# A change to a kernel

A Trainium2 kernel in Tile. Each change is traced through the code before it is run; then its result is given, and at the end why.

## The inputs

From the reference program:

~~~python
D_MODEL = 2048
BATCH = 1
SEQ = 256
DEPTH = 2
D_MIX = D_MODEL
GLA_HEADS = 4
GLA_DV = D_MIX // 2 // GLA_HEADS
GLA_DK = GLA_DV // 2
GLA_GATE_RANK = 16
GLA_TAU = 16.0
GLA_CHUNK = 64
RET_HEADS = 4
RET_DV = D_MIX // 2 // RET_HEADS
RET_DK = RET_DV
RET_CHUNK = 64
ROPE_BASE = 10000.0
D_FF = 4 * D_MODEL
EPS = 1e-6
MAX_POS_OFFSET = 1024
GLA_QK = GLA_HEADS * GLA_DK
GLA_V = GLA_HEADS * GLA_DV
RET_QK = RET_HEADS * RET_DK
RET_V = RET_HEADS * RET_DV
D_IN_PROJ = 2 * GLA_QK + 2 * GLA_V + GLA_GATE_RANK + 2 * RET_QK + 2 * RET_V
kernel_name = "hybrid_gla_retention_sqrelu"
_drawn_inputs = setup_inputs
def setup_inputs(seed: int = 0) -> dict:
    key = jax.random.key(seed)
    ks = jax.random.split(key, 16)
    f32 = jnp.float32
    x = jax.random.normal(ks[0], (BATCH, SEQ, D_MODEL), f32)
    offsets = jax.random.randint(ks[1], (BATCH, 1), 0, MAX_POS_OFFSET, dtype=jnp.int32)
    positions = offsets + jnp.arange(SEQ, dtype=jnp.int32)[None, :]
    def gain(k, n):
        return 1.0 + 0.02 * jax.random.normal(k, (DEPTH, n), f32)
    return {
        "x": x,
        "positions": positions,
        "attn_norm": gain(ks[2], D_MODEL),
        "w_in": jax.random.normal(ks[3], (DEPTH, D_MODEL, D_IN_PROJ), f32) * D_MODEL ** -0.5,
        "gla_gate_up": jax.random.normal(ks[4], (DEPTH, GLA_GATE_RANK, GLA_QK), f32) * GLA_GATE_RANK ** -0.5,
        "gla_gate_bias": 0.1 * jax.random.normal(ks[5], (DEPTH, GLA_QK), f32),
        "gla_out_norm": gain(ks[6], GLA_V),
        "ret_norm_gain": gain(ks[7], RET_V),
        "ret_norm_bias": 0.02 * jax.random.normal(ks[8], (DEPTH, RET_V), f32),
        "w_out": jax.random.normal(ks[9], (DEPTH, D_MIX, D_MODEL), f32) * D_MIX ** -0.5,
        "mlp_norm": gain(ks[10], D_MODEL),
        "w_up": jax.random.normal(ks[11], (DEPTH, D_MODEL, D_FF), f32) * D_MODEL ** -0.5,
        "w_down": jax.random.normal(ks[12], (DEPTH, D_FF, D_MODEL), f32) * D_FF ** -0.5,
        "final_norm": 1.0 + 0.02 * jax.random.normal(ks[13], (D_MODEL,), f32),
    }
def setup_inputs(seed=0):
    import zlib
    import numpy as np
    out = dict(_drawn_inputs(seed))
    spreads = {}
    factors = {'gla_out_norm': 16.832,
     'ret_norm_gain': 17.141,
     'ret_norm_bias': 17.105,
     'final_norm': 21.565,
     'mlp_norm': 4.134}
    for name, (base, spread) in spreads.items():
        noise = np.random.default_rng([zlib.crc32(name.encode()), seed]).standard_normal(out[name].shape)
        drawn = base * np.exp(spread * noise) if base else spread * noise
        out[name] = __import__('jax').numpy.asarray(drawn.astype(out[name].dtype))
    for name, factor in factors.items():
        out[name] = (out[name] * factor).astype(out[name].dtype)
    return out
~~~

## The kernel

This version passes the check below.

~~~python
from contextlib import ExitStack
import numpy as np
import concourse.bass as bass
import concourse.tile as tile
from concourse import mybir
from concourse._compat import with_exitstack
F32 = mybir.dt.float32
F32R = mybir.dt.float32r
I32 = mybir.dt.int32
AF = mybir.ActivationFunctionType
ALU = mybir.AluOpType
PSUM = bass.MemoryType.PSUM
P = 128
D = 2048
S = 256
DEPTH = 2
KT = D // P
NT = S // P
H = 4
DV = 256
GDK = 128
RANK = 16
CH = 64
DFF = 4 * D
FB = 16
NFB = DFF // P // FB
EPS = 1e-6
VS = DV + RANK
GLA_Q, GLA_K, GLA_V, GLA_G = 0, 512, 1024, 2048
GLA_R = 3072
RET_Q, RET_K, RET_V, RET_G = 3088, 4112, 5136, 6160
def w_in_plan():
    def v(g, h):
        return [("v", g, "v", h, (GLA_V if g == "g" else RET_V) + h * DV)]
    def gate(g, h):
        o = (GLA_G if g == "g" else RET_G) + h * DV
        return [("t", g, f"g{i}", h, o + i * P) for i in range(2)]
    def gla(h):
        return [("t", "g", "k0", h, GLA_K + h * GDK), ("t", "g", "q0", h, GLA_Q + h * GDK)]
    def ret(h):
        return [("t", "r", f"{n}{i}", h, o + h * DV + i * P) for n, o in (("k", RET_K), ("q", RET_Q))
                for i in range(2)]
    plan = gate("g", 0) + gate("g", 1) + v("g", 0) + gate("g", 2) + gla(0)
    plan += v("g", 1) + gla(1) + v("g", 2) + gla(2) + gate("g", 3) + v("g", 3) + gla(3)
    for h in range(2):
        plan += gate("r", h) + v("r", h) + ret(h)
    plan += v("r", 2) + ret(2) + v("r", 3) + ret(3) + gate("r", 2) + gate("r", 3)
    return plan
NFIRST = 4
C_DM, C_TRI, C_ID, C_MSK, C_ONE, C_N = 0, 1024, 1152, 1280, 1536, 1537
N_ATT, N_MLP, N_FIN, N_GLA, N_RG, N_RB, N_INV, N_N = 0, 32, 64, 80, 96, 112, 128, 129
TWO_PI = 2.0 * np.pi
PI1 = 6.28125
PI2 = float(np.float32(np.round((TWO_PI - PI1) * 2**21) / 2**21))
PI3 = float(np.float32(TWO_PI - PI1 - PI2))
PI_F = float(np.nextafter(np.float32(np.pi), np.float32(0)))
MAGIC = 12582912.0
def constants():
    c = np.zeros((P, C_N), np.float32)
    p = np.arange(P)[:, None]
    i = np.arange(S)[None, :]
    for h in range(H):
        lg = np.float64(np.log1p(-(np.float32(2.0) ** np.float32(-5 - h)), dtype=np.float32))
        m = np.where(i >= p, np.exp(lg * np.maximum(i - p, 0)), 0.0) / 16.0
        c[:, C_DM + h * S:C_DM + (h + 1) * S] = m
    j = np.arange(P)[None, :]
    c[:, C_TRI:C_TRI + P] = np.where((p <= j) & (p // CH == j // CH), 1.0 / 16.0, 0.0)
    c[:, C_ID:C_ID + P] = np.eye(P)
    c[:, C_ONE] = 1.0
    c[:, C_MSK:C_MSK + S] = i >= p
    return c
@with_exitstack
def hybrid_kernel(ctx: ExitStack, tc: tile.TileContext, xT, positions, w_first, w_in_t, w_in_v, w_in_v0,
                  w_out, w_up, w_down, gate_up, norms, consts, out):
    nc = tc.nc
    pool = lambda name, bufs, **kw: ctx.enter_context(tc.tile_pool(name=name, bufs=bufs, **kw))
    cp = pool("const", 1)
    rawp = pool("raw", 3)
    hip = pool("hi", 4)
    lop = pool("lo", 4)
    zp = pool("z", 33)
    tp = pool("tmp", 12)
    hp = pool("head", 14)
    mp = pool("mix", 2)
    sp = pool("small", 4)
    accp = pool("acc", 4, space=PSUM)
    mxp = pool("mx", 4, space=PSUM)
    V, A, G, T = nc.vector, nc.scalar, nc.gpsimd, nc.tensor
    x = cp.tile([P, KT, S], F32, name="x")
    cst = cp.tile([P, C_N], F32, name="cst")
    nrm = cp.tile([P, N_N], F32, name="nrm")
    nc.scalar.dma_start(out=nrm, in_=norms)
    pos = tp.tile([P, S], F32, tag="t", name="pos").bitcast(I32)
    nc.scalar.dma_start(out=pos, in_=positions.broadcast_to([P, S]))
    wup = cp.tile([RANK + 1, DEPTH, H * GDK], F32, name="wup")
    dm = lambda h: cst[:, C_DM + h * S:C_DM + (h + 1) * S]
    tri = cst[:, C_TRI:C_TRI + P]
    ident = cst[:, C_ID:C_ID + P]
    ones = cst[:, C_ONE:C_ONE + 1]
    msk = cst[:, C_MSK:C_MSK + S].bitcast(I32)
    def tmp(name):
        return tp.tile([P, S], F32, tag="t", name=name)
    def head(name, n=S):
        return hp.tile([P, S], F32, tag="h", name=name)[:, :n]
    def tt(out, a, b, op, e=None):
        return (e or V).tensor_tensor(out=out, in0=a, in1=b, op=op)
    def stt(out, a, s, b, op0, op1):
        return V.scalar_tensor_tensor(out=out, in0=a, scalar=s, in1=b, op0=op0, op1=op1)
    cos = cp.tile([P, S], F32, name="cos")
    sin = cp.tile([P, S], F32, name="sin")
    def rotary_angles():
        ang = tmp("ang")
        rnd = tmp("rnd")
        V.tensor_copy(out=ang, in_=pos)
        V.tensor_scalar(out=ang, in0=ang, scalar1=nrm[:, N_INV:N_INV + 1], scalar2=None, op0=ALU.mult)
        V.tensor_scalar(out=rnd, in0=ang, scalar1=1.0 / TWO_PI, scalar2=MAGIC, op0=ALU.mult, op1=ALU.add)
        V.tensor_scalar(out=rnd, in0=rnd, scalar1=MAGIC, scalar2=None, op0=ALU.subtract)
        for c in (PI1, PI2, PI3):
            stt(ang, rnd, -c, ang, ALU.mult, ALU.add)
        V.tensor_scalar(out=ang, in0=ang, scalar1=PI_F, scalar2=-PI_F, op0=ALU.min, op1=ALU.max)
        return ang
    def rotary_tables(ang):
        half_pi = cp.tile([P, 1], F32, name="half_pi")
        V.memset(half_pi, float(np.pi / 2))
        mag = tmp("mag")
        A.activation(out=mag, in_=ang, func=AF.Abs)
        A.activation(out=sin, in_=ang, func=AF.Sin)
        A.activation(out=cos, in_=mag, func=AF.Sin, bias=half_pi[:, 0:1], scale=-1.0)
        nc.scalar.preload_act_table_set("natural_log_exp_and_others")
    def load(src, n):
        raw = rawp.tile([P, 8 * VS], F32, tag="raw", name="raw")
        nc.sync.dma_start(out=raw[:, :n], in_=src)
        return raw[:, :n]
    def split(raw):
        n = raw.shape[1]
        hi = hip.tile([P, 4 * VS], F32R, tag="hi", name="hi")
        lo = lop.tile([P, 4 * VS], F32R, tag="lo", name="lo")
        A.copy(out=hi[:, :n], in_=raw)
        tt(lo[:, :n], raw, hi[:, :n].bitcast(F32), ALU.subtract)
        return hi, lo
    def mat(src, zs):
        acc = accp.tile([P, 512], F32, tag="acc", name="acc")
        raw = load(src, 2 * 8 * P)
        for u in range(2):
            hi, lo = split(raw[:, u * 8 * P:(u + 1) * 8 * P])
            for kk in range(8):
                k = 8 * u + kk
                ks = slice(kk * P, (kk + 1) * P)
                T.matmul(acc, hi[:, ks], zs[k], start=(k == 0), stop=False)
                T.matmul(acc[:, :S], lo[:, ks], zs[k][:, :S], start=False, stop=(k == KT - 1))
        return acc
    def total(acc):
        r = tmp("right")
        A.copy(out=r, in_=acc[:, S:])
        a = tmp("sum")
        tt(a, acc[:, :S], r, ALU.add)
        return a
    def ztile():
        return zp.tile([P, 2 * S], F32R, tag="z", name="z")
    def to_z(src):
        z = ztile()
        A.copy(out=z[:, :S], in_=src)
        tt(z[:, S:], src, z[:, :S].bitcast(F32), ALU.subtract)
        return z
    def rsqrt(v, n, y):
        t = sp.tile([P, 4], F32, tag="rs_t", name="rs_t")
        V.tensor_scalar(out=t[:, :n].bitcast(I32), in0=v.bitcast(I32), scalar1=1, scalar2=None,
                        op0=ALU.logical_shift_right)
        V.tensor_scalar(out=y[:, :n].bitcast(I32), in0=t[:, :n].bitcast(I32), scalar1=-1.0,
                        scalar2=float(0x5F3759DF), op0=ALU.mult, op1=ALU.add)
        for _ in range(3):
            tt(t[:, :n], y[:, :n], y[:, :n], ALU.mult)
            stt(t[:, :n], t[:, :n], -0.5, v, ALU.mult, ALU.mult)
            stt(y[:, :n], t[:, :n], 1.5, y[:, :n], ALU.add, ALU.mult)
    class Norm:
        def __init__(self, col):
            self.col, self.acc, self.z, self.R = col, None, [], None
        def scaled(self, k):
            g = nrm[:, self.col + k:self.col + k + 1]
            z = ztile()
            A.activation(out=z[:, :S], in_=x[:, k, :], func=AF.Copy, scale=g)
            stt(z[:, S:], x[:, k, :], g, z[:, :S].bitcast(F32), ALU.mult, ALU.subtract)
            self.z.append(z)
        def square(self, k):
            sq = tmp("sq")
            A.activation(out=sq, in_=x[:, k, :], func=AF.Square)
            if self.acc is None:
                self.acc = sq
            else:
                acc = tmp("sqacc")
                tt(acc, self.acc, sq, ALU.add)
                self.acc = acc
        def add(self, k):
            if self.col is not None:
                self.scaled(k)
            self.square(k)
        def scale(self):
            ps = mxp.tile([P, 512], F32, tag="mx", name="ps_r")
            n = self.acc.shape[1] // S
            for t in range(NT):
                for i in range(n):
                    c = i * S + t * P
                    T.matmul(ps[:, t:t + 1], self.acc[:, c:c + P], ones, start=(i == 0), stop=(i == n - 1))
            v = sp.tile([P, NT], F32, tag="rv", name="rv")
            V.tensor_scalar(out=v, in0=ps[:, :NT], scalar1=1.0 / D, scalar2=EPS, op0=ALU.mult, op1=ALU.add)
            r = cp.tile([P, NT], F32, tag="r_tok", name="r_tok", bufs=2)
            rsqrt(v, NT, r)
            self.r = r
        def spread(self):
            ps = mxp.tile([P, 512], F32, tag="mx", name="ps_R")
            for t in range(NT):
                T.matmul(ps[:, t * P:(t + 1) * P], self.r[:, t:t + 1].broadcast_to([P, P]), ident,
                         start=True, stop=True)
            R = cp.tile([P, S], F32, tag="R", name="R", bufs=2)
            A.copy(out=R, in_=ps[:, :S])
            self.R = R
    pending, now = [], [0]
    def after(n, fn, *args):
        pending.append((now[0] + n, fn, args))
    def step():
        now[0] += 1
        for p in [p for p in pending if p[0] <= now[0]]:
            pending.remove(p)
            p[1](*p[2])
    def add_squares(acc, sq):
        G.tensor_tensor(out=acc, in0=acc, in1=sq, op=ALU.add)
    s_sb = [(cp.tile([P, S], F32, name=f"s0_{i}"), cp.tile([P, P], F32, name=f"s1_{i}")) for i in range(2)]
    for a, b in s_sb:
        G.memset(a, 0.0)
        G.memset(b, 0.0)
    def load_x(a, b):
        nc.sync.dma_start(out=x[:, a:b, :], in_=xT[:, a:b, :])
    norm = Norm(N_ATT)
    first = [accp.tile([P, 512], F32, tag="acc", name="acc") for _ in range(NFIRST)]
    sqs = mp.tile([P, 4 * S], F32, tag="sqs", name="sqs", bufs=1)
    norm.acc = sqs
    load_x(0, 2)
    raws = [load(w_first[0], 8 * P)]
    load_x(2, 4)
    for i in range(8):
        if i + 1 < 8:
            raws.append(load(w_first[i + 1], 8 * P))
        if i % 2 == 1 and i < 7:
            load_x(2 * i + 2, 2 * i + 6)
        if i == 3:
            nc.scalar.dma_start(out=cst, in_=consts)
            nc.scalar.dma_start(out=wup, in_=gate_up)
        for k in (2 * i, 2 * i + 1):
            norm.scaled(k)
        hi, lo = split(raws[i])
        for kk in range(2):
            k = 2 * i + kk
            for m in range(NFIRST):
                ks = slice((kk * NFIRST + m) * P, (kk * NFIRST + m + 1) * P)
                T.matmul(first[m], hi[:, ks], norm.z[k], start=(k == 0), stop=False)
                T.matmul(first[m][:, :S], lo[:, ks], norm.z[k][:, :S], start=False, stop=(k == KT - 1))
        if i % 2 == 1:
            q = i // 2
            sq = sqs if q == 0 else mp.tile([P, 4 * S], F32, tag="sq4", name="sq4", bufs=1)
            A.activation(out=sq.rearrange("p (k s) -> p k s", k=4), in_=x[:, 4 * q:4 * q + 4, :], func=AF.Square)
            if q:
                add_squares(sqs, sq)
        if i == 1:
            ang = rotary_angles()
    rotary_tables(ang)
    ti = 0
    for l in range(DEPTH):
        z_att = norm.z
        mix = [None] * KT
        st = {}
        now[0] = 0
        cosR = mp.tile([P, S], F32, tag="cosR", name="cosR", bufs=1)
        sinR = mp.tile([P, S], F32, tag="sinR", name="sinR", bufs=1)
        late = []
        def with_R(fn, *args):
            if norm.R is None:
                late.append((fn, args))
            else:
                fn(*args)
        def spread():
            norm.spread()
            tt(cosR, cos, norm.R, ALU.mult)
            tt(sinR, sin, norm.R, ALU.mult)
            for fn, args in late:
                fn(*args)
        def values(g, h):
            n = VS if (g, h) == ("g", 0) else DV
            ps = [mxp.tile([P, 512], F32, tag="mx", name=f"ps_v{t}") for t in range(NT)]
            for half in range(2):
                if n == VS:
                    src = w_in_v0[l, half]
                else:
                    src = w_in_v[l, (h - 1) if g == "g" else (H - 1 + h), half]
                raw = load(src, 8 * n)
                for u in range(2):
                    hi, lo = split(raw[:, u * 4 * n:(u + 1) * 4 * n])
                    for kk in range(4):
                        k = 8 * half + 4 * u + kk
                        ks = slice(kk * n, (kk + 1) * n)
                        for t in range(NT):
                            zh = z_att[k][:, t * P:(t + 1) * P]
                            zl = z_att[k][:, S + t * P:S + (t + 1) * P]
                            T.matmul(ps[t][:, :n], zh, hi[:, ks], start=(k == 0), stop=False)
                            T.matmul(ps[t][:, :n], zh, lo[:, ks], start=False, stop=False)
                            T.matmul(ps[t][:, :n], zl, hi[:, ks], start=False, stop=(k == KT - 1))
                if half == 0:
                    step()
            if n == VS:
                gr = sp.tile([P, NT, RANK], F32, tag="gr", name="gr", bufs=1)
                for t in range(NT):
                    A.activation(out=gr[:, t, :], in_=ps[t][:, DV:VS], func=AF.Copy, scale=norm.r[:, t:t + 1])
                after(1, gates_t, gr)
            v = mp.tile([P, NT, DV], F32, tag="v", name="v", bufs=2)
            for t in range(NT):
                A.activation(out=v[:, t, :], in_=ps[t][:, :DV], func=AF.Copy, scale=norm.r[:, t:t + 1])
            st[g, h]["v"] = v
        def gates_t(gr):
            grT = head("grT")[:RANK + 1, :]
            V.memset(grT, 1.0)
            pt = mxp.tile([P, 512], F32, tag="mx", name="ps_gr")
            for t in range(NT):
                T.transpose(pt[:RANK, t * P:(t + 1) * P], gr[:, t, :], ident)
            V.tensor_copy(out=grT[:RANK, :], in_=pt[:RANK, :S])
            after(1, gates, grT)
        def gates(grT):
            la = []
            for t in range(NT):
                pz = mxp.tile([P, 512], F32, tag="mx", name="ps_z")
                T.matmul(pz, grT[:, t * P:(t + 1) * P], wup[:, l, :], start=True, stop=True)
                a = mp.tile([P, 512], F32, tag="la", name="la", bufs=2)
                for i in range(2):
                    cs = slice(i * S, (i + 1) * S)
                    e = tmp("ge")
                    A.activation(out=e, in_=pz[:, cs], func=AF.Abs)
                    A.activation(out=e, in_=e, func=AF.Exp, scale=-1.0)
                    A.activation(out=e, in_=e, func=AF.Ln, bias=1.0)
                    stt(a[:, cs], pz[:, cs], 0.0, e, ALU.min, ALU.subtract)
                la.append(a)
            st["la"] = la
        def silu_gate(g, h, a):
            gt = tmp("g")
            tt(gt, a, norm.R, ALU.mult)
            e = tmp("ge")
            A.activation(out=e, in_=gt, func=AF.Exp, scale=-1.0)
            V.tensor_scalar(out=e, in0=e, scalar1=1.0, scalar2=None, op0=ALU.add)
            V.reciprocal(out=e, in_=e)
            sg = head("sg")
            tt(sg, gt, e, ALU.mult)
            st[g, h]["sg"].append(sg)
        def gla_decay(h):
            pb = mxp.tile([P, 512], F32, tag="mx", name="ps_b")
            for t in range(NT):
                T.matmul(pb[:, t * P:(t + 1) * P], st["la"][t][:, h * GDK:(h + 1) * GDK], tri, start=True, stop=True)
            bl = sp.tile([P, 4], F32, tag="bl", name="bl")
            V.tensor_copy(out=bl, in_=pb[:, CH - 1:S:CH])
            eb = head("eb")
            enb = head("enb")
            et = head("et", 3 * CH)
            A.activation(out=eb, in_=pb[:, :S], func=AF.Exp)
            A.activation(out=enb, in_=pb[:, :S], func=AF.Exp, scale=-1.0)
            for c in range(3):
                A.activation(out=et[:, c * CH:(c + 1) * CH], in_=pb[:, c * CH:(c + 1) * CH], func=AF.Exp,
                             scale=-1.0, bias=bl[:, c:c + 1])
            st["g", h].update(eb=eb, enb=enb, et=et)
        def gla_k(h, a):
            d = st["g", h]
            kr = tmp("kr")
            tt(kr, a, norm.R, ALU.mult)
            d["kd"] = head("kd")
            d["kt"] = head("kt", 3 * CH)
            tt(d["kd"], kr, d["enb"], ALU.mult)
            tt(d["kt"], kr[:, :3 * CH], d["et"], ALU.mult)
        def gla_q(h, a):
            d = st["g", h]
            eb = d["eb"]
            qr = tmp("qr")
            tt(qr, a, norm.R, ALU.mult)
            qd = head("qd")
            stt(qd, qr, GDK ** -0.5, eb, ALU.mult, ALU.mult)
            qx = head("qx", 3 * CH)
            d1 = eb[:, 2 * CH - 1:2 * CH]
            d2 = eb[:, 3 * CH - 1:3 * CH]
            V.tensor_scalar(out=qx[:, :CH], in0=qd[:, 2 * CH:3 * CH], scalar1=d1, scalar2=None, op0=ALU.mult)
            V.tensor_scalar(out=qx[:, 2 * CH:], in0=qd[:, 3 * CH:], scalar1=d2, scalar2=None, op0=ALU.mult)
            V.tensor_scalar(out=qx[:, CH:2 * CH], in0=qx[:, 2 * CH:], scalar1=d1, scalar2=None, op0=ALU.mult)
            d.update(qd=qd, qx=qx)
        def gla_scores(h):
            d = st["g", h]
            kd, kt, qd, qx = d["kd"], d["kt"], d["qd"], d["qx"]
            ps = mxp.tile([P, 512], F32, tag="mx", name="ps_s")
            def mm(rows, cols, k, q):
                T.matmul(ps[rows, cols], k, q, start=True, stop=True)
            up, dn, c = slice(0, CH), slice(CH, P), lambda a, b: slice(a * CH, b * CH)
            mm(slice(0, P), c(0, 2), kd[:, :P], qd[:, :P])
            mm(up, c(1, 2), kt[:, c(0, 1)], qd[:, c(1, 2)])
            mm(up, c(2, 4), kt[:, c(0, 1)], qx[:, c(0, 2)])
            mm(dn, c(2, 3), kt[:, c(1, 2)], qd[:, c(2, 3)])
            mm(dn, c(3, 4), kt[:, c(1, 2)], qx[:, c(2, 3)])
            mm(slice(0, P), c(4, 6), kd[:, P:], qd[:, P:])
            mm(up, c(5, 6), kt[:, c(2, 3)], qd[:, c(3, 4)])
            s0, s1 = s_sb[h % 2]
            V.copy_predicated(out=s0, mask=msk, data=ps[:, :S])
            V.copy_predicated(out=s1, mask=msk[:, :P], data=ps[:, S:S + P])
            d["s"] = (s0, s1)
        def rotate(a, b):
            u, w = tmp("u"), tmp("w")
            o = [head("rot0"), head("rot1")]
            tt(o[0], a, cosR, ALU.mult)
            tt(u, b, sinR, ALU.mult)
            tt(o[0], o[0], u, ALU.subtract)
            tt(o[1], b, cosR, ALU.mult)
            tt(w, a, sinR, ALU.mult)
            tt(o[1], o[1], w, ALU.add)
            return o
        def ret_scores(h):
            d = st["r", h]
            k, q = d["k"], d["q"]
            ps = mxp.tile([P, 512], F32, tag="mx", name="ps_s")
            for i in range(2):
                T.matmul(ps[:, :S], k[i][:, :P], q[i], start=(i == 0), stop=(i == 1))
            for i in range(2):
                T.matmul(ps[:, S:S + P], k[i][:, P:], q[i][:, P:], start=(i == 0), stop=(i == 1))
            s0, s1 = head("s0"), head("s1", P)
            tt(s0, ps[:, :S], dm(h), ALU.mult)
            tt(s1, ps[:, S:S + P], dm(h)[:, :P], ALU.mult)
            d["s"] = (s0, s1)
        def head_out(g, h):
            d = st[g, h]
            (s0, s1), v = d["s"], d["v"]
            po = mxp.tile([P, NT, DV], F32, tag="mx", name="ps_o")
            T.matmul(po[:, 0, :], s0[:, :P], v[:, 0, :], start=True, stop=True)
            T.matmul(po[:, 1, :], s0[:, P:], v[:, 0, :], start=True, stop=False)
            T.matmul(po[:, 1, :], s1, v[:, 1, :], start=False, stop=True)
            mv = sp.tile([P, NT, 2], F32, tag="mv", name="mv")
            for t in range(NT):
                bs = sp.tile([P, 6], F32, tag="bs", name="bs")
                V.bn_stats(out=bs, in_=po[:, t, :])
                V.bn_aggr(out=mv[:, t, :], in_=bs)
            ms = sp.tile([P, NT], F32, tag="ms", name="ms")
            if g == "g":
                tt(ms, mv[:, :, 0], mv[:, :, 0], ALU.mult)
                stt(ms, ms, EPS, mv[:, :, 1], ALU.add, ALU.add)
            else:
                V.tensor_scalar(out=ms, in0=mv[:, :, 1], scalar1=EPS, scalar2=None, op0=ALU.add)
            y = sp.tile([P, NT], F32, tag="rs_y", name="rs_y")
            rsqrt(ms, NT, y)
            on = [head("on0"), head("on1")]
            for t in range(NT):
                if g == "g":
                    V.tensor_scalar(out=on[t], in0=po[:, t, :], scalar1=y[:, t:t + 1], scalar2=None, op0=ALU.mult)
                else:
                    V.tensor_scalar(out=on[t], in0=po[:, t, :], scalar1=mv[:, t, 0:1],
                                    scalar2=y[:, t:t + 1], op0=ALU.subtract, op1=ALU.mult)
            d["on"] = on
        def head_mix(g, h):
            d = st[g, h]
            pt = mxp.tile([P, 2, S], F32, tag="mx", name="ps_t")
            for i in range(2):
                for t in range(NT):
                    T.transpose(pt[:, i, t * P:(t + 1) * P], d["on"][t][:, i * P:(i + 1) * P], ident)
            for i in range(2):
                f = l * 8 + 2 * h + i
                m = tmp("m")
                col = (N_GLA if g == "g" else N_RG) + f
                stt(m, pt[:, i, :], nrm[:, col:col + 1], d["sg"][i], ALU.mult, ALU.mult)
                if g == "r":
                    m2 = tmp("m2")
                    stt(m2, d["sg"][i], nrm[:, N_RB + f:N_RB + f + 1], m, ALU.mult, ALU.add)
                    m = m2
                mix[(0 if g == "g" else 8) + 2 * h + i] = to_z(m)
        plan = w_in_plan()
        for n, (what, g, part, h, _) in enumerate(plan):
            d = st.setdefault((g, h), {"sg": []})
            if what == "v":
                values(g, h)
            else:
                if l == 0 and n < NFIRST:
                    acc = first[n]
                else:
                    acc = mat(w_in_t[ti], z_att)
                    ti += 1
                if part == "k0" and g == "g":
                    gla_decay(h)
                a = total(acc)
                if part[0] == "g":
                    with_R(silu_gate, g, h, a)
                    if g == "r" and h >= H - 2 and part == "g1":
                        after(0, head_mix, g, h)
                elif g == "g":
                    if part == "k0":
                        gla_k(h, a)
                    else:
                        gla_q(h, a)
                        after(1, gla_scores, h)
                        after(2, head_out, g, h)
                        after(4, head_mix, g, h)
                else:
                    d.setdefault("ab", []).append(a)
                    if part[1] == "1":
                        d[part[0]] = rotate(*d.pop("ab"))
                    if part == "q1":
                        after(1, ret_scores, h)
                        after(2, head_out, g, h)
                        if h < H - 2:
                            after(4, head_mix, g, h)
            n0 = NFIRST - 1 if l == 0 else 0
            if n == n0:
                norm.scale()
            if n == n0 + 1:
                spread()
            step()
        def residual(acc, m):
            tt(x[:, m, :], x[:, m, :], acc[:, :S], ALU.add)
            tt(x[:, m, :], x[:, m, :], acc[:, S:], ALU.add)
        norm = Norm(N_MLP + l * KT)
        for m in range(KT):
            acc = mat(w_out[l, m], mix)
            residual(acc, m)
            norm.add(m)
            step()
        after(1, norm.scale)
        after(2, norm.spread)
        nxt = Norm(N_ATT + (l + 1) * KT if l + 1 < DEPTH else None)
        late = []
        def up(a, us, f):
            if norm.R is None:
                late.append((a, us, f))
                return
            while late:
                up(*late.pop(0))
            g = tmp("ug")
            tt(g, a, norm.R, ALU.mult)
            u = tmp("uu")
            stt(u, g, 0.0, g, ALU.max, ALU.mult)
            us[f] = to_z(u)
        for b in range(NFB):
            us = [None] * FB
            for f in range(FB):
                acc = mat(w_up[l, b * FB + f], norm.z)
                a = total(acc)
                step()
                up(a, us, f)
            for m in range(KT):
                acc = mat(w_down[l, b, m], us)
                residual(acc, m)
                if b == NFB - 1:
                    nxt.add(m)
                step()
        norm = nxt
    norm.scale()
    norm.spread()
    for q in range(4):
        y = rawp.tile([P, 8 * VS], F32, tag="raw", name="raw")[:, :4 * S].rearrange("p (k s) -> p k s", k=4)
        for i in range(4):
            k = 4 * q + i
            stt(y[:, i, :], x[:, k, :], nrm[:, N_FIN + k:N_FIN + k + 1], norm.R, ALU.mult, ALU.mult)
        nc.sync.dma_start(out=out[:, 4 * q:4 * q + 4, :], in_=y)
def tiles_of(w):
    *lead, kp, mj = w.shape
    a = w.reshape(*lead, kp // P, P, mj // P, P)
    n = len(lead)
    a = a.transpose(*range(n), n + 2, n + 1, n, n + 3)
    return np.ascontiguousarray(a).reshape(*lead, mj // P, P, (kp // P) * P)
def strips_of(w):
    *lead, kp, n = w.shape
    a = w.reshape(*lead, 2, 8, P, n)
    m = len(lead)
    a = a.transpose(*range(m), m, m + 2, m + 1, m + 3)
    return np.ascontiguousarray(a).reshape(*lead, 2, P, 8 * n)
def first_of(w):
    a = w.reshape(KT // 2, 2, P, NFIRST * P)
    return np.ascontiguousarray(a.transpose(0, 2, 1, 3)).reshape(KT // 2, P, 2 * NFIRST * P)
def columns(a):
    return np.ascontiguousarray(a.reshape(-1, P).T)
def kernel(**inputs):
    import concourse.bacc as _bacc
    from concourse.bass_utils import run_bass_kernel_spmd as _run
    a = {k: np.asarray(v) for k, v in inputs.items()}
    w_in = a["w_in"]
    plan = w_in_plan()
    t_cols = np.concatenate([w_in[:, :, c:c + P] for what, _, _, _, c in plan if what == "t"], axis=2)
    v_cols = [c for what, _, _, _, c in plan if what == "v"]
    v0 = np.concatenate([w_in[:, :, v_cols[0]:v_cols[0] + DV], w_in[:, :, GLA_R:GLA_R + RANK]], axis=2)
    vs = np.stack([w_in[:, :, c:c + DV] for c in v_cols[1:]], axis=1)
    w_down = a["w_down"].reshape(DEPTH, NFB, FB * P, D)
    arrays = {
        "xT": np.ascontiguousarray(a["x"][0].reshape(S, KT, P).transpose(2, 1, 0)),
        "positions": np.ascontiguousarray(a["positions"]),
        "w_first": first_of(t_cols[0, :, :NFIRST * P]),
        "w_in_t": tiles_of(t_cols).reshape(-1, P, D)[NFIRST:],
        "w_in_v": strips_of(vs),
        "w_in_v0": strips_of(v0),
        "w_out": tiles_of(a["w_out"]),
        "w_up": tiles_of(a["w_up"]),
        "w_down": tiles_of(w_down),
        "gate_up": np.ascontiguousarray(
            np.concatenate([a["gla_gate_up"], a["gla_gate_bias"][:, None, :]], axis=1).transpose(1, 0, 2)),
        "norms": np.ascontiguousarray(np.concatenate(
            [columns(a[n]) for n in ("attn_norm", "mlp_norm", "final_norm", "gla_out_norm",
                                     "ret_norm_gain", "ret_norm_bias")]
            + [(10000.0 ** (-np.arange(0, DV, 2) / DV)).astype(np.float32)[:, None]], axis=1)),
        "consts": constants(),
    }
    nc = _bacc.Bacc("TRN2", target_bir_lowering=False, num_devices=1)
    args = [nc.dram_tensor(n, v.shape, mybir.dt.from_np(v.dtype), kind="ExternalInput").ap()
            for n, v in arrays.items()]
    args.append(nc.dram_tensor("y", (P, KT, S), F32, kind="ExternalOutput").ap())
    with tile.TileContext(nc) as tc:
        hybrid_kernel(tc, *args)
    r = _run(nc, [arrays], core_ids=[0])
    y = r.results[0]["y"]
    return np.ascontiguousarray(y.transpose(2, 1, 0)).reshape(1, S, D)
~~~

## The check

Each version is built for the chip and then run in the instruction-level simulator with its race detector on. The run must end, and the outputs must be finite and agree with the reference within bounds. A version can fail by a data race, a semaphore race, a deadlock, NaN or inf, wrong values, a read of memory that it has not written, or a refusal by the build. The simulator fills memory that was never written with NaN and refuses most reads of bytes that still belong to an earlier tile. Tile gives a tile its slot at its first write; tiles of one tag take their slots in the order in which the code first writes them, while other ready work may be reordered; a deadlock over slots is found when the kernel is built.

## Change 1, to the kernel above

~~~diff
--- before.py
+++ after.py
@@ -40,13 +40,17 @@
     def ret(h):
         return [("t", "r", f"{n}{i}", h, o + h * DV + i * P) for n, o in (("k", RET_K), ("q", RET_Q))
                 for i in range(2)]
-    plan = gate("g", 0) + gate("g", 1) + v("g", 0) + gate("g", 2) + gla(0)
-    plan += v("g", 1) + gla(1) + v("g", 2) + gla(2) + gate("g", 3) + v("g", 3) + gla(3)
-    for h in range(2):
-        plan += gate("r", h) + v("r", h) + ret(h)
-    plan += v("r", 2) + ret(2) + v("r", 3) + ret(3) + gate("r", 2) + gate("r", 3)
-    return plan
+    plan = []
+    for h in range(H):
+        plan += ret(h) + v("r", h) + gate("r", h)
+    for h in range(H - 2):
+        plan += gla(h) + v("g", h) + gate("g", h)
+    a, b = H - 2, H - 1
+    return plan + gla(a) + gla(b) + v("g", a) + v("g", b) + gate("g", a) + gate("g", b)
 NFIRST = 4
+SC, OU, MX = 3, 5, 7
+AHEAD = 2
+MIX_ORDER = list(range(8, 16)) + list(range(8))
 C_DM, C_TRI, C_ID, C_MSK, C_ONE, C_N = 0, 1024, 1152, 1280, 1536, 1537
 N_ATT, N_MLP, N_FIN, N_GLA, N_RG, N_RB, N_INV, N_N = 0, 32, 64, 80, 96, 112, 128, 129
 TWO_PI = 2.0 * np.pi
@@ -71,7 +75,7 @@
     return c
 @with_exitstack
 def hybrid_kernel(ctx: ExitStack, tc: tile.TileContext, xT, positions, w_first, w_in_t, w_in_v, w_in_v0,
-                  w_out, w_up, w_down, gate_up, norms, consts, out):
+                  w_out_first, w_out, w_up, w_down, gate_up, norms, consts, out):
     nc = tc.nc
     pool = lambda name, bufs, **kw: ctx.enter_context(tc.tile_pool(name=name, bufs=bufs, **kw))
     cp = pool("const", 1)
@@ -90,8 +94,8 @@
     cst = cp.tile([P, C_N], F32, name="cst")
     nrm = cp.tile([P, N_N], F32, name="nrm")
     nc.scalar.dma_start(out=nrm, in_=norms)
+    A.preload_act_table_set("trig_and_small")
     pos = tp.tile([P, S], F32, tag="t", name="pos").bitcast(I32)
-    nc.scalar.dma_start(out=pos, in_=positions.broadcast_to([P, S]))
     wup = cp.tile([RANK + 1, DEPTH, H * GDK], F32, name="wup")
     dm = lambda h: cst[:, C_DM + h * S:C_DM + (h + 1) * S]
     tri = cst[:, C_TRI:C_TRI + P]
@@ -106,31 +110,44 @@
         return (e or V).tensor_tensor(out=out, in0=a, in1=b, op=op)
     def stt(out, a, s, b, op0, op1):
         return V.scalar_tensor_tensor(out=out, in0=a, scalar=s, in1=b, op0=op0, op1=op1)
-    cos = cp.tile([P, S], F32, name="cos")
-    sin = cp.tile([P, S], F32, name="sin")
+    trig = cp.tile([P, 2, S], F32, name="trig")
+    sin, cos = trig[:, 0, :], trig[:, 1, :]
     def rotary_angles():
-        ang = tmp("ang")
         rnd = tmp("rnd")
-        V.tensor_copy(out=ang, in_=pos)
-        V.tensor_scalar(out=ang, in0=ang, scalar1=nrm[:, N_INV:N_INV + 1], scalar2=None, op0=ALU.mult)
-        V.tensor_scalar(out=rnd, in0=ang, scalar1=1.0 / TWO_PI, scalar2=MAGIC, op0=ALU.mult, op1=ALU.add)
+        V.tensor_copy(out=sin, in_=pos)
+        V.tensor_scalar(out=sin, in0=sin, scalar1=nrm[:, N_INV:N_INV + 1], scalar2=None, op0=ALU.mult)
+        V.tensor_scalar(out=rnd, in0=sin, scalar1=1.0 / TWO_PI, scalar2=MAGIC, op0=ALU.mult, op1=ALU.add)
         V.tensor_scalar(out=rnd, in0=rnd, scalar1=MAGIC, scalar2=None, op0=ALU.subtract)
         for c in (PI1, PI2, PI3):
-            stt(ang, rnd, -c, ang, ALU.mult, ALU.add)
-        V.tensor_scalar(out=ang, in0=ang, scalar1=PI_F, scalar2=-PI_F, op0=ALU.min, op1=ALU.max)
-        return ang
-    def rotary_tables(ang):
-        half_pi = cp.tile([P, 1], F32, name="half_pi")
-        V.memset(half_pi, float(np.pi / 2))
-        mag = tmp("mag")
-        A.activation(out=mag, in_=ang, func=AF.Abs)
-        A.activation(out=sin, in_=ang, func=AF.Sin)
-        A.activation(out=cos, in_=mag, func=AF.Sin, bias=half_pi[:, 0:1], scale=-1.0)
-        nc.scalar.preload_act_table_set("natural_log_exp_and_others")
-    def load(src, n):
-        raw = rawp.tile([P, 8 * VS], F32, tag="raw", name="raw")
-        nc.sync.dma_start(out=raw[:, :n], in_=src)
-        return raw[:, :n]
+            stt(sin, rnd, -c, sin, ALU.mult, ALU.add)
+        V.tensor_scalar(out=sin, in0=sin, scalar1=PI_F, scalar2=-PI_F, op0=ALU.min, op1=ALU.max)
+        stt(cos, sin, -1.0, sin, ALU.mult, ALU.max)
+        V.tensor_scalar(out=cos, in0=cos, scalar1=-1.0, scalar2=float(np.pi / 2), op0=ALU.mult, op1=ALU.add)
+    def rotary_tables():
+        A.activation(out=trig, in_=trig, func=AF.Sin)
+        tc.keep_in_program_order(A.preload_act_table_set("natural_log_exp_and_others"))
+    def w_pieces():
+        for i in range(KT // 2):
+            yield w_first[i], 1
+        ti, vi = 0, 0
+        for l in range(DEPTH):
+            for n, (what, *_) in enumerate(w_in_plan()):
+                if what == "v":
+                    for half in range(2):
+                        yield (w_in_v0[l, half] if vi == 0 else w_in_v[l, vi - 1, half]), 2
+                    vi = (vi + 1) % (2 * H)
+                elif l or n >= NFIRST:
+                    yield w_in_t[ti], 2
+                    ti += 1
+            for i in range(KT // 4):
+                yield w_out_first[l, i], 2
+            for m in range(NFIRST, KT):
+                yield w_out[l, m - NFIRST], 2
+            for b in range(NFB):
+                for f in range(FB):
+                    yield w_up[l, b * FB + f], 2
+                for m in range(KT):
+                    yield w_down[l, b, m], 2
     def split(raw):
         n = raw.shape[1]
         hi = hip.tile([P, 4 * VS], F32R, tag="hi", name="hi")
@@ -138,17 +155,49 @@
         A.copy(out=hi[:, :n], in_=raw)
         tt(lo[:, :n], raw, hi[:, :n].bitcast(F32), ALU.subtract)
         return hi, lo
-    def mat(src, zs):
-        acc = accp.tile([P, 512], F32, tag="acc", name="acc")
-        raw = load(src, 2 * 8 * P)
+    def split_pieces():
+        for src, parts in w_pieces():
+            raw = rawp.tile([P, 8 * VS], F32, tag="raw", name="raw")
+            n = src.shape[-1]
+            nc.sync.dma_start(out=raw[:, :n], in_=src)
+            for u in range(parts):
+                yield split(raw[:, u * (n // parts):(u + 1) * (n // parts)])
+    stream, ahead = split_pieces(), []
+    def take(n=AHEAD):
+        while len(ahead) <= n:
+            ahead.append(next(stream, None))
+        return ahead.pop(0)
+    def mm3(acc, hi, lo, j, z, k):
+        js = slice(j * P, (j + 1) * P)
+        T.matmul(acc, hi[:, js], z, start=(k == 0), stop=False)
+        T.matmul(acc[:, :S], lo[:, js], z[:, :S], start=False, stop=(k == KT - 1))
+    def new_acc():
+        return accp.tile([P, 512], F32, tag="acc", name="acc")
+    def mat(zs):
+        acc = new_acc()
         for u in range(2):
-            hi, lo = split(raw[:, u * 8 * P:(u + 1) * 8 * P])
+            hi, lo = take()
             for kk in range(8):
-                k = 8 * u + kk
-                ks = slice(kk * P, (kk + 1) * P)
-                T.matmul(acc, hi[:, ks], zs[k], start=(k == 0), stop=False)
-                T.matmul(acc[:, :S], lo[:, ks], zs[k][:, :S], start=False, stop=(k == KT - 1))
+                mm3(acc, hi, lo, kk, zs[8 * u + kk], 8 * u + kk)
         return acc
+    def mats(zs, order, before, done):
+        accs = [new_acc() for _ in range(NFIRST)]
+        kept = []
+        for i in range(KT // 2):
+            before(i)
+            hi, lo = take()
+            if i < 6:
+                for kk in range(2):
+                    for m in range(NFIRST):
+                        mm3(accs[m], hi, lo, kk * NFIRST + m, zs[order[2 * i + kk]], 2 * i + kk)
+            else:
+                kept.append((hi, lo))
+        for m in range(NFIRST):
+            for i, (hi, lo) in enumerate(kept):
+                for kk in range(2):
+                    k = 12 + 2 * i + kk
+                    mm3(accs[m], hi, lo, kk * NFIRST + m, zs[order[k]], k)
+            done(m, accs[m])
     def total(acc):
         r = tmp("right")
         A.copy(out=r, in_=acc[:, S:])
@@ -169,9 +218,10 @@
         V.tensor_scalar(out=y[:, :n].bitcast(I32), in0=t[:, :n].bitcast(I32), scalar1=-1.0,
                         scalar2=float(0x5F3759DF), op0=ALU.mult, op1=ALU.add)
         for _ in range(3):
-            tt(t[:, :n], y[:, :n], y[:, :n], ALU.mult)
-            stt(t[:, :n], t[:, :n], -0.5, v, ALU.mult, ALU.mult)
-            stt(y[:, :n], t[:, :n], 1.5, y[:, :n], ALU.add, ALU.mult)
+            tt(t[:, :n], y[:, :n], y[:, :n], ALU.mult, G)
+            tt(t[:, :n], t[:, :n], v, ALU.mult, G)
+            G.tensor_scalar(out=t[:, :n], in0=t[:, :n], scalar1=-0.5, scalar2=1.5, op0=ALU.mult, op1=ALU.add)
+            tt(y[:, :n], y[:, :n], t[:, :n], ALU.mult, G)
     class Norm:
         def __init__(self, col):
             self.col, self.acc, self.z, self.R = col, None, [], None
@@ -222,48 +272,41 @@
         for p in [p for p in pending if p[0] <= now[0]]:
             pending.remove(p)
             p[1](*p[2])
-    def add_squares(acc, sq):
-        G.tensor_tensor(out=acc, in0=acc, in1=sq, op=ALU.add)
     s_sb = [(cp.tile([P, S], F32, name=f"s0_{i}"), cp.tile([P, P], F32, name=f"s1_{i}")) for i in range(2)]
     for a, b in s_sb:
         G.memset(a, 0.0)
         G.memset(b, 0.0)
     def load_x(a, b):
         nc.sync.dma_start(out=x[:, a:b, :], in_=xT[:, a:b, :])
+    def load_x(a, b):
+        nc.sync.dma_start(out=x[:, a:b, :], in_=xT[:, a:b, :])
     norm = Norm(N_ATT)
-    first = [accp.tile([P, 512], F32, tag="acc", name="acc") for _ in range(NFIRST)]
-    sqs = mp.tile([P, 4 * S], F32, tag="sqs", name="sqs", bufs=1)
-    norm.acc = sqs
-    load_x(0, 2)
-    raws = [load(w_first[0], 8 * P)]
-    load_x(2, 4)
-    for i in range(8):
-        if i + 1 < 8:
-            raws.append(load(w_first[i + 1], 8 * P))
-        if i % 2 == 1 and i < 7:
+    norm.acc = mp.tile([P, 4 * S], F32, tag="sqs", name="sqs", bufs=1)
+    first = []
+    def begin(i):
+        if i == 0:
+            load_x(0, 2)
+        if i % 2 == 0 and i < 6:
             load_x(2 * i + 2, 2 * i + 6)
+        if i == 6:
+            load_x(14, 16)
+        if i == 2:
+            nc.sync.dma_start(out=pos, in_=positions.broadcast_to([P, S]))
         if i == 3:
             nc.scalar.dma_start(out=cst, in_=consts)
             nc.scalar.dma_start(out=wup, in_=gate_up)
         for k in (2 * i, 2 * i + 1):
             norm.scaled(k)
-        hi, lo = split(raws[i])
-        for kk in range(2):
-            k = 2 * i + kk
-            for m in range(NFIRST):
-                ks = slice((kk * NFIRST + m) * P, (kk * NFIRST + m + 1) * P)
-                T.matmul(first[m], hi[:, ks], norm.z[k], start=(k == 0), stop=False)
-                T.matmul(first[m][:, :S], lo[:, ks], norm.z[k][:, :S], start=False, stop=(k == KT - 1))
         if i % 2 == 1:
             q = i // 2
-            sq = sqs if q == 0 else mp.tile([P, 4 * S], F32, tag="sq4", name="sq4", bufs=1)
+            sq = norm.acc if q == 0 else mp.tile([P, 4 * S], F32, tag="sq4", name="sq4", bufs=1)
             A.activation(out=sq.rearrange("p (k s) -> p k s", k=4), in_=x[:, 4 * q:4 * q + 4, :], func=AF.Square)
             if q:
-                add_squares(sqs, sq)
-        if i == 1:
-            ang = rotary_angles()
-    rotary_tables(ang)
-    ti = 0
+                G.tensor_tensor(out=norm.acc, in0=norm.acc, in1=sq, op=ALU.add)
+        if i == 5:
+            rotary_angles()
+    mats(norm.z, range(KT), begin, lambda m, acc: first.append(total(acc)))
+    rotary_tables()
     for l in range(DEPTH):
         z_att = norm.z
         mix = [None] * KT
@@ -284,16 +327,11 @@
             for fn, args in late:
                 fn(*args)
         def values(g, h):
-            n = VS if (g, h) == ("g", 0) else DV
+            n = VS if (g, h) == ("r", 0) else DV
             ps = [mxp.tile([P, 512], F32, tag="mx", name=f"ps_v{t}") for t in range(NT)]
             for half in range(2):
-                if n == VS:
-                    src = w_in_v0[l, half]
-                else:
-                    src = w_in_v[l, (h - 1) if g == "g" else (H - 1 + h), half]
-                raw = load(src, 8 * n)
                 for u in range(2):
-                    hi, lo = split(raw[:, u * 4 * n:(u + 1) * 4 * n])
+                    hi, lo = take()
                     for kk in range(4):
                         k = 8 * half + 4 * u + kk
                         ks = slice(kk * n, (kk + 1) * n)
@@ -426,6 +464,9 @@
             d["s"] = (s0, s1)
         def head_out(g, h):
             d = st[g, h]
+            if "v" not in d:
+                after(1, head_out, g, h)
+                return
             (s0, s1), v = d["s"], d["v"]
             po = mxp.tile([P, NT, DV], F32, tag="mx", name="ps_o")
             T.matmul(po[:, 0, :], s0[:, :P], v[:, 0, :], start=True, stop=True)
@@ -454,6 +495,9 @@
             d["on"] = on
         def head_mix(g, h):
             d = st[g, h]
+            if len(d["sg"]) < 2:
+                after(1, head_mix, g, h)
+                return
             pt = mxp.tile([P, 2, S], F32, tag="mx", name="ps_t")
             for i in range(2):
                 for t in range(NT):
@@ -474,35 +518,27 @@
             if what == "v":
                 values(g, h)
             else:
-                if l == 0 and n < NFIRST:
-                    acc = first[n]
-                else:
-                    acc = mat(w_in_t[ti], z_att)
-                    ti += 1
+                a = first[n] if l == 0 and n < NFIRST else total(mat(z_att))
                 if part == "k0" and g == "g":
                     gla_decay(h)
-                a = total(acc)
                 if part[0] == "g":
                     with_R(silu_gate, g, h, a)
-                    if g == "r" and h >= H - 2 and part == "g1":
-                        after(0, head_mix, g, h)
                 elif g == "g":
                     if part == "k0":
                         gla_k(h, a)
                     else:
                         gla_q(h, a)
-                        after(1, gla_scores, h)
-                        after(2, head_out, g, h)
-                        after(4, head_mix, g, h)
+                        after(SC, gla_scores, h)
+                        after(OU, head_out, g, h)
+                        after(MX, head_mix, g, h)
                 else:
                     d.setdefault("ab", []).append(a)
                     if part[1] == "1":
                         d[part[0]] = rotate(*d.pop("ab"))
                     if part == "q1":
-                        after(1, ret_scores, h)
-                        after(2, head_out, g, h)
-                        if h < H - 2:
-                            after(4, head_mix, g, h)
+                        after(SC, ret_scores, h)
+                        after(OU, head_out, g, h)
+                        after(MX, head_mix, g, h)
             n0 = NFIRST - 1 if l == 0 else 0
             if n == n0:
                 norm.scale()
@@ -513,10 +549,12 @@
             tt(x[:, m, :], x[:, m, :], acc[:, :S], ALU.add)
             tt(x[:, m, :], x[:, m, :], acc[:, S:], ALU.add)
         norm = Norm(N_MLP + l * KT)
-        for m in range(KT):
-            acc = mat(w_out[l, m], mix)
+        def out_tile(m, acc):
             residual(acc, m)
             norm.add(m)
+        mats(mix, MIX_ORDER, lambda i: i % 2 or step(), out_tile)
+        for m in range(NFIRST, KT):
+            out_tile(m, mat(mix))
             step()
         after(1, norm.scale)
         after(2, norm.spread)
@@ -536,12 +574,11 @@
         for b in range(NFB):
             us = [None] * FB
             for f in range(FB):
-                acc = mat(w_up[l, b * FB + f], norm.z)
-                a = total(acc)
+                a = total(mat(norm.z))
                 step()
                 up(a, us, f)
             for m in range(KT):
-                acc = mat(w_down[l, b, m], us)
+                acc = mat(us)
                 residual(acc, m)
                 if b == NFB - 1:
                     nxt.add(m)
@@ -567,9 +604,10 @@
     m = len(lead)
     a = a.transpose(*range(m), m, m + 2, m + 1, m + 3)
     return np.ascontiguousarray(a).reshape(*lead, 2, P, 8 * n)
-def first_of(w):
-    a = w.reshape(KT // 2, 2, P, NFIRST * P)
-    return np.ascontiguousarray(a.transpose(0, 2, 1, 3)).reshape(KT // 2, P, 2 * NFIRST * P)
+def first_of(w, n):
+    *lead, kp, mj = w.shape
+    a = np.moveaxis(w.reshape(*lead, KT // n, n, P, mj), -2, -3)
+    return np.ascontiguousarray(a).reshape(*lead, KT // n, P, n * mj)
 def columns(a):
     return np.ascontiguousarray(a.reshape(-1, P).T)
 def kernel(**inputs):
@@ -582,15 +620,17 @@
     v_cols = [c for what, _, _, _, c in plan if what == "v"]
     v0 = np.concatenate([w_in[:, :, v_cols[0]:v_cols[0] + DV], w_in[:, :, GLA_R:GLA_R + RANK]], axis=2)
     vs = np.stack([w_in[:, :, c:c + DV] for c in v_cols[1:]], axis=1)
+    w_out_first = a["w_out"].reshape(DEPTH, KT, P, D)[:, MIX_ORDER, :, :NFIRST * P]
     w_down = a["w_down"].reshape(DEPTH, NFB, FB * P, D)
     arrays = {
         "xT": np.ascontiguousarray(a["x"][0].reshape(S, KT, P).transpose(2, 1, 0)),
         "positions": np.ascontiguousarray(a["positions"]),
-        "w_first": first_of(t_cols[0, :, :NFIRST * P]),
+        "w_first": first_of(t_cols[0, :, :NFIRST * P], 2),
         "w_in_t": tiles_of(t_cols).reshape(-1, P, D)[NFIRST:],
         "w_in_v": strips_of(vs),
         "w_in_v0": strips_of(v0),
-        "w_out": tiles_of(a["w_out"]),
+        "w_out_first": first_of(w_out_first.reshape(DEPTH, D, NFIRST * P), 4),
+        "w_out": tiles_of(a["w_out"][:, :, NFIRST * P:]),
         "w_up": tiles_of(a["w_up"]),
         "w_down": tiles_of(w_down),
         "gate_up": np.ascontiguousarray(
~~~

### Trace

1. The hunks in order.
 - `w_in_plan` is rebuilt: retention heads first, each `ret(h) + v + gate`, then GLA heads. `SC, OU, MX, AHEAD, MIX_ORDER` are new.
 - The signature gains `w_out_first`. The `pos` DMA moves to `begin(2)`, and the table preload `trig_and_small` is added.
 - `cos`/`sin` become halves of `trig`, and the angles are computed in place.
 - `w_pieces`, `split_pieces`, `take`, `mm3`, `mat` and `mats` replace `load` (tags raw, hi, lo, acc).
 - The `rsqrt` iterations go to `G`.
 - The prologue becomes `begin` plus `mats`, and `first` holds totals (tag t).
 - `values` widens for ("r", 0) and takes pieces from the stream.
 - `head_out` and `head_mix` postpone themselves.
 - The plan loop uses the new delays, `w_out_first` goes through `mats`, and `w_out` and the MLP loops use `mat`.
 - The host arrays `w_first`, `w_out_first` and `w_out` are regrouped.

2. Stream against consumers. `w_pieces` yields 8 `w_first` pieces of one split each. It then walks the plan: a "v" entry gives two halves of two splits, which meets the two-by-two `take()` in `values`; a "t" entry gives one source of two splits, which meets `mat`. Layer 0 skips n < 4. `vi` runs 0..7 and wraps, so `w_in_v[l, vi-1]` is index 0..6 in plan order, the order `vs` is stacked in. `w_out_first` gives 4 sources of 2 splits, 8 takes. `w_out` has 12 tiles, index m-4. The counts agree.

3. Widths. `w_out_first` is regrouped with n=4, so a row is 4*512 = 2048 columns, halved to 1024: two k blocks by four m blocks, as `mm3` indexes `kk * NFIRST + m`. `w_first` with n=2 gives 1024 in one part. A `raw` tile has 8*272 = 2176 columns, and `v0` needs 8*272. It fits.

4. Do kept `hi`/`lo` slots run out? In `mats`, trip 6 keeps piece 6 and trip 7 keeps piece 7; with two ahead, pieces 6, 7, 8 and 9 are live in 4 buffers. Piece 10 needs the slot of piece 6, and its split is written after the `kept` matmuls, which need nothing later. Closed by that order.

5. Accumulation groups in `mats`: the first trip gives k=0 with `start=True` on the full 512 columns, one bank per accumulator; a middle trip i=3 gives k=6 and 7; the last gives k=14 and 15, with `stop` on 15. Each accumulator fills its own 2 KiB bank, so no `first_mm` clears another group's bits.

6. Rotary angles. `pos` is loaded at `begin(2)` and read at `begin(5)` through `V.tensor_copy(out=sin, in_=pos)`. `cos` becomes max(-a, a), then pi/2 - |a|; one `Sin` covers both halves. `rotary_tables()` runs after `mats` and before the layers. The raw tables have their writer.

7. `rsqrt` on `G`: `t`, `v` and `y` are SBUF tiles of `sp` or `cp`. The Trainium skill bars GPSIMD from PSUM, and no operand here is in PSUM. The algebra, y*(1.5 - 0.5*v*y*y), is kept.

8. The new plan order and the norm spread. `ret(0)` expands to k0, k1, q0, q1, so plan entries 0 to 3 are retention projections. The rotated tables come from `cosR = mp.tile(...)`, `sinR = mp.tile(...)`, created per layer, whose only writers are in `spread`: `tt(cosR, cos, norm.R, ALU.mult)` and the matching `sinR` line.
 The loop calls it with `n0 = NFIRST - 1 if l == 0 else 0` and `if n == n0 + 1: spread()`, after the entry's own body.
 Question: does any entry use `cosR` before that?

9. Layer 0 by hand.
 - n=0, k0: `a = first[0]`, appended to `d["ab"]`.
 - n=1, k1: `part[1] == "1"`, so `d[part[0]] = rotate(*d.pop("ab"))` runs at once. `rotate` begins `tt(o[0], a, cosR, ALU.mult)`.
 - n=2, q0: appended.
 - n=3, q1: `rotate` again, then `norm.scale()`.
 - n=4, v: `values`, then `spread()`.
 Two calls of `rotate` are therefore traced before `cosR` and `sinR` have any writer. `norm.R` itself is still None then.

10. Is that call postponed? `with_R` defers a function while `norm.R is None`, but only `silu_gate` goes through it: `with_R(silu_gate, g, h, a)`. The `rotate` call is a bare context line. The offsets of the hunks around `spread` and `rotate` stay at 38 lines from `values` to `head_out`, so both bodies are unaltered. In the earlier plan `ret(0)` came after all GLA entries, far past `spread`; the reordering removes that cover.

11. Layer 1: n0 = 0, so `spread()` follows the body of n=1, and the body of n=1 is k1, which calls `rotate`. The read precedes the write there as well, on the fresh `cosR` of that layer.

12. Could the later write serve the earlier read? Dependencies follow the traced order: `rotate` at n=1 is a reader with no earlier writer, and `spread` at n=4 becomes a write after that read. A tile gets its slot only at its first write, so at the read `cosR` has no bytes of its own. The question ends in a read of unwritten memory on every schedule, in `rot0` and `rot1`, feeding `ret_scores(0)`.

13. Remaining places, briefly. `values("r", 0)` at n=4 reads `norm.r`, written at n=3. `gates` is queued from there, many entries before `gla_decay(0)`. `head_out` and `head_mix` requeue themselves until `v` and two `sg` tiles exist. `MIX_ORDER` puts heads g2 and g3 at positions 12 to 15, read in trips 6 and 7 after several steps. The duplicate `load_x` is harmless. Head-tag occupancy with the longer delays is not summed.

14. Weighing. The stream, accumulators and angles hold. The `rotate` calls at n=1 and n=3 consume `cosR` and `sinR` before `spread` has written them, independent of timing and of data. It should surface as a read of never-written memory; an outright rejection by the builder, or the NaN fill reaching the outputs, are less likely labels for the same fault.

Verdict before the run: it reads memory that it has not written, or goes out of bounds (chance of passing: 3 in 100).

### Result

The version read memory that it had not written, or went out of bounds.

~~~text
RuntimeError: Attempt to read data for sbuf tensor cosR_390 (id: 74) accessed memory that's uninitialized
~~~

## Trying a fix

Steps 9 to 12 found this fault: `cosR_390` is the layer's `cosR` tile, read by `rotate` before `spread` writes it. The repair must put `rotate` behind `spread`; `with_R` already does that for `silu_gate`, and the new plan order can stay.

~~~diff
--- before.py
+++ after.py
@@ -451,4 +451,6 @@
             tt(o[1], o[1], w, ALU.add)
             return o
+        def rotated(d, name, ab):
+            d[name] = rotate(*ab)
         def ret_scores(h):
             d = st["r", h]
@@ -535,5 +537,5 @@
                     d.setdefault("ab", []).append(a)
                     if part[1] == "1":
-                        d[part[0]] = rotate(*d.pop("ab"))
+                        with_R(rotated, d, part[0], d.pop("ab"))
                     if part == "q1":
                         after(SC, ret_scores, h)
~~~

`spread` writes `cosR` and `sinR` before it runs the `late` list, so every `rotate` now follows its writers. In layer 0 that is n=4; `ret_scores(0)`, queued at count 3 for 6, fires only after it. The four held totals fit the 12 buffers of tag t, and head-tag liveness stays under 14 by count. The mixes for g2 and g3 finish before `w_out`. The remaining risk is a fault in the stream or in `rsqrt` that the stop hid. Chance of passing: 87 in 100.

The patched version passed the check.

The run confirms that `rotate` had to follow `spread` and that no further fault stops this kernel; it was not run on a chip. The patch cures the fault and keeps the new plan. It gives up only the rotations' earlier place in the traced order. The counts of buffers in the forecast are borne out only as far as no deadlock arose. `head_mix` still tests `d["sg"]` and not `d["on"]`, which the present delays fill in time.

## Why change 1 failed

The deciding rule, that a read must come after a write in program order, comes from the code and the message. By the code a chip would be harmed: the rotated keys and queries would use whatever bytes lay there (not run).

The trace in hindsight. The forecast was right, and by the real cause. Steps 8 to 10 decided it. The slot arithmetic of step 4 and the widths of step 3 recount correctly. Step 10 gives a wrong reason for one of its two bodies: `spread` stands before `values`, where the hunk offset is 43 on both sides (270 to 313, then 284 to 327), and only `rotate` lies in the stretch at 38. Its conclusion, that both bodies are unaltered, holds.

Step 13 has one false phrase: heads g2 and g3 "read in trips 6 and 7". In the `else` of `if i < 6`, those trips only run `kept.append((hi, lo))`; positions 12 to 15 are read afterwards, in the loop over `kept`. The "last" trip of step 5, with k=14 and 15, likewise only keeps its piece; its matmuls come in that loop, and the flags are as stated.

The result settles step 14's doubt: the build accepted the kernel and the simulator objected to the read itself. Head-tag occupancy, left unsummed in step 13, caused no deadlock over slots, since that is found when the kernel is built and the build accepted it; the patched version passed with the same delays.

To carry over. When a change reorders a work plan, find for each entry the point where its reads are traced, at once or through a deferral helper, and check that every table it reads is written before that point in the new order, in each layer.
